# Seven-product (Winograd form of Strassen) up-projection for paired tiles in the second layer's first FFN

A Trainium2 kernel in Tile, reviewed for correctness before it was run.

## The reference

~~~python
import jax, jax.numpy as jnp
from jax import lax
import numpy as np
D_MODEL = 1024
BATCH = 1
SEQ = 256
DEPTH = 2
GRID_W = 64
CTX_LEN = 256
EPS = 1e-6
ROPE_BASE = 10000.0
N_MOD = 9
D_FF = 2816
RET_HEADS = 8
RET_QK_DIM = 64
RET_V_DIM = 128
RET_CHUNK = 128
RET_QK_WIDTH = RET_HEADS * RET_QK_DIM
RET_V_WIDTH = RET_HEADS * RET_V_DIM
RET_SCALE = RET_QK_DIM ** -0.5
MLA_HEADS = 8
MLA_Q_RANK = 384
MLA_KV_RANK = 256
MLA_NOPE_DIM = 64
MLA_ROPE_DIM = 32
MLA_V_DIM = 64
MLA_QK_DIM = MLA_NOPE_DIM + MLA_ROPE_DIM
MLA_OUT_WIDTH = MLA_HEADS * MLA_V_DIM
MLA_SCALE = MLA_QK_DIM ** -0.5
Q_BLOCK = 128
IN_PARTS = (
    ("ret_q", RET_QK_WIDTH),
    ("ret_k", RET_QK_WIDTH),
    ("ret_v", RET_V_WIDTH),
    ("ret_g", RET_V_WIDTH),
    ("mla_dq", MLA_Q_RANK),
    ("mla_dkv", MLA_KV_RANK),
    ("mla_kr", MLA_ROPE_DIM),
    ("gate_ret", D_MODEL),
    ("gate_mla", D_MODEL),
)
IN_WIDTH = 2 * RET_QK_WIDTH + 2 * RET_V_WIDTH + MLA_Q_RANK + MLA_KV_RANK + MLA_ROPE_DIM + 2 * D_MODEL
ALL_PARTS = ("ret_q", "ret_k", "ret_v", "ret_g", "mla_dq", "mla_dkv", "mla_kr", "gate_ret", "gate_mla")
CTX_KV_PARTS = ("ret_k", "ret_v", "mla_dkv", "mla_kr")
kernel_name = "hybrid_retention_mla_macaron_dit"
def rmsnorm(x, gain=None):
    xf = x.astype(jnp.float32)
    y = xf * lax.rsqrt(jnp.mean(xf * xf, axis=-1, keepdims=True) + EPS)
    if gain is not None:
        y = y * gain.astype(jnp.float32)
    return y.astype(x.dtype)
def modulate(h, shift, scale):
    return h * (1.0 + scale) + shift
def swiglu(h, w1, w3, w2):
    return (jax.nn.silu(h @ w1) * (h @ w3)) @ w2
def heads(t, dim):
    return t.reshape(t.shape[0], t.shape[1], -1, dim)
def flip(t):
    return jnp.flip(t, axis=1)
def axial_rope_tables(length, n_freq):
    rows = length // GRID_W
    row = jnp.repeat(jnp.arange(rows, dtype=jnp.float32), GRID_W)
    col = jnp.tile(jnp.arange(GRID_W, dtype=jnp.float32), rows)
    inv_freq = jnp.power(ROPE_BASE, -jnp.arange(n_freq, dtype=jnp.float32) / n_freq)
    ang_r = row[:, None] * inv_freq[None, :]
    ang_c = col[:, None] * inv_freq[None, :]
    return (jnp.cos(ang_r), jnp.sin(ang_r), jnp.cos(ang_c), jnp.sin(ang_c))
def _rotate(x, cos, sin):
    n = cos.shape[-1]
    x1, x2 = x[..., :n], x[..., n:]
    cos = cos[:, None, :]
    sin = sin[:, None, :]
    return jnp.concatenate([x1 * cos - x2 * sin, x2 * cos + x1 * sin], axis=-1)
def axial_rope(x, tables):
    cos_r, sin_r, cos_c, sin_c = tables
    half = x.shape[-1] // 2
    xf = x.astype(jnp.float32)
    out = jnp.concatenate([_rotate(xf[..., :half], cos_r, sin_r),
                           _rotate(xf[..., half:], cos_c, sin_c)], axis=-1)
    return out.astype(x.dtype)
def in_projection(h, w_in, names):
    offsets = {}
    start = 0
    for name, width in IN_PARTS:
        offsets[name] = (start, width)
        start += width
    w = jnp.concatenate([w_in[:, offsets[n][0]:offsets[n][0] + offsets[n][1]] for n in names], axis=1)
    y = h @ w
    out = {}
    pos = 0
    for n in names:
        width = offsets[n][1]
        out[n] = y[..., pos:pos + width]
        pos += width
    return out
def retention_chunkwise(q, k, v, log_g, state0):
    B, L, H, dk = q.shape
    dv = v.shape[-1]
    C = RET_CHUNK
    N = L // C
    q = q.astype(jnp.float32).reshape(B, N, C, H, dk)
    k = k.astype(jnp.float32).reshape(B, N, C, H, dk)
    v = v.astype(jnp.float32).reshape(B, N, C, H, dv)
    idx = jnp.arange(C, dtype=jnp.float32)
    diff = idx[:, None] - idx[None, :]
    decay_intra = jnp.where(diff >= 0, jnp.exp(log_g[:, None, None] * jnp.maximum(diff, 0.0)), 0.0)
    scores = jnp.einsum('bnihd,bnjhd->bnhij', q, k) * decay_intra
    o_intra = jnp.einsum('bnhij,bnjhe->bnihe', scores, v)
    k_dec = k * jnp.exp(log_g[None, :] * (C - 1.0 - idx)[:, None])[:, :, None]
    kv_chunk = jnp.einsum('bnjhd,bnjhe->nbhde', k_dec, v)
    chunk_decay = jnp.exp(log_g * C)[None, :, None, None]
    def step(state, kv_n):
        return chunk_decay * state + kv_n, state
    final_state, state_prev = lax.scan(step, state0, kv_chunk)
    q_dec = q * jnp.exp(log_g[None, :] * (idx + 1.0)[:, None])[:, :, None]
    o_cross = jnp.einsum('bnihd,nbhde->bnihe', q_dec, state_prev)
    return (o_intra + o_cross).reshape(B, L, H, dv), final_state
def decayed_state(k, v, log_g):
    L = k.shape[1]
    pos = jnp.arange(L, dtype=jnp.float32)
    w = jnp.exp(log_g[None, :] * (L - 1.0 - pos)[:, None])
    return jnp.einsum('blhd,lh,blhe->bhde', k.astype(jnp.float32), w, v.astype(jnp.float32))
def retention_output(o, g_raw, ret_gn, w_ret_out):
    B, L = o.shape[0], o.shape[1]
    mu = jnp.mean(o, axis=-1, keepdims=True)
    var = jnp.mean(jnp.square(o - mu), axis=-1, keepdims=True)
    n = ((o - mu) * lax.rsqrt(var + EPS)).reshape(B, L, RET_V_WIDTH) * ret_gn.astype(jnp.float32)
    return (jax.nn.silu(g_raw) * n.astype(g_raw.dtype)) @ w_ret_out
def ret_qk(t, rope):
    t = heads(t, RET_QK_DIM)
    return t if rope is None else axial_rope(t, rope)
def mla_queries(dq, q_norm, w_uq, rope):
    q = heads(rmsnorm(dq, q_norm) @ w_uq, MLA_QK_DIM)
    if rope is None:
        return q
    return jnp.concatenate([q[..., :MLA_NOPE_DIM], axial_rope(q[..., MLA_NOPE_DIM:], rope)], axis=-1)
def mla_keys_values(dkv, kr, kv_norm, w_ukv, rope):
    kv = heads(rmsnorm(dkv, kv_norm) @ w_ukv, MLA_NOPE_DIM + MLA_V_DIM)
    k_nope, v = kv[..., :MLA_NOPE_DIM], kv[..., MLA_NOPE_DIM:]
    k_rope = kr[:, :, None, :]
    if rope is not None:
        k_rope = axial_rope(k_rope, rope)
    k_rope = jnp.broadcast_to(k_rope, k_nope.shape[:-1] + (MLA_ROPE_DIM,))
    return jnp.concatenate([k_nope, k_rope], axis=-1), v
def softmax_attend(q, k, v):
    s = jnp.einsum('bqhd,bkhd->bhqk', q, k).astype(jnp.float32) * MLA_SCALE
    p = jax.nn.softmax(s, axis=-1).astype(v.dtype)
    return jnp.einsum('bhqk,bkhe->bqhe', p, v)
def blocked_attend(q, k, v):
    B, L, H, d = q.shape
    qb = q.reshape(B, L // Q_BLOCK, Q_BLOCK, H, d).transpose(1, 0, 2, 3, 4)
    o = lax.map(lambda blk: softmax_attend(blk, k, v), qb)
    return o.transpose(1, 0, 2, 3, 4).reshape(B, L, H, v.shape[-1])
def merge(ret_b, mla_b, gate_ret, gate_mla, w_o):
    return (jax.nn.sigmoid(gate_ret) * ret_b + jax.nn.sigmoid(gate_mla) * mla_b) @ w_o
def token_mixer(h_lat, h_ctx, w_in, ret_decay_fwd, ret_decay_bwd, ret_gn,
                mla_q_norm, mla_kv_norm, w_uq, w_ukv, w_ret_out, w_mla_out, w_o,
                ret_rope, mla_rope, need_ctx_out):
    B, L = h_lat.shape[0], h_lat.shape[1]
    log_g_f = -jnp.exp(ret_decay_fwd.astype(jnp.float32))
    log_g_b = -jnp.exp(ret_decay_bwd.astype(jnp.float32))
    pl = in_projection(h_lat, w_in, ALL_PARTS)
    pc = in_projection(h_ctx, w_in, ALL_PARTS if need_ctx_out else CTX_KV_PARTS)
    kc = ret_qk(pc["ret_k"], None) * RET_SCALE
    vc = heads(pc["ret_v"], RET_V_DIM)
    if need_ctx_out:
        zero_state = jnp.zeros((B, RET_HEADS, RET_QK_DIM, RET_V_DIM), jnp.float32)
        qc = ret_qk(pc["ret_q"], None)
        oc_f, sc_f = retention_chunkwise(qc, kc, vc, log_g_f, zero_state)
        oc_b, sc_b = retention_chunkwise(flip(qc), flip(kc), flip(vc), log_g_b, zero_state)
        ret_c = retention_output(oc_f + flip(oc_b), pc["ret_g"], ret_gn, w_ret_out)
    else:
        sc_f = decayed_state(kc, vc, log_g_f)
        sc_b = decayed_state(flip(kc), flip(vc), log_g_b)
    ql = ret_qk(pl["ret_q"], ret_rope)
    kl = ret_qk(pl["ret_k"], ret_rope) * RET_SCALE
    vl = heads(pl["ret_v"], RET_V_DIM)
    ol_f, _ = retention_chunkwise(ql, kl, vl, log_g_f, sc_f)
    ol_b, _ = retention_chunkwise(flip(ql), flip(kl), flip(vl), log_g_b, sc_b)
    ret_l = retention_output(ol_f + flip(ol_b), pl["ret_g"], ret_gn, w_ret_out)
    kc_m, vc_m = mla_keys_values(pc["mla_dkv"], pc["mla_kr"], mla_kv_norm, w_ukv, None)
    ql_m = mla_queries(pl["mla_dq"], mla_q_norm, w_uq, mla_rope)
    kl_m, vl_m = mla_keys_values(pl["mla_dkv"], pl["mla_kr"], mla_kv_norm, w_ukv, mla_rope)
    k_all = jnp.concatenate([kl_m, kc_m], axis=1)
    v_all = jnp.concatenate([vl_m, vc_m], axis=1)
    mla_l = blocked_attend(ql_m, k_all, v_all).reshape(B, L, MLA_OUT_WIDTH) @ w_mla_out
    out_lat = merge(ret_l, mla_l, pl["gate_ret"], pl["gate_mla"], w_o)
    if not need_ctx_out:
        return out_lat, None
    qc_m = mla_queries(pc["mla_dq"], mla_q_norm, w_uq, None)
    mla_c = softmax_attend(qc_m, kc_m, vc_m).reshape(B, h_ctx.shape[1], MLA_OUT_WIDTH) @ w_mla_out
    out_ctx = merge(ret_c, mla_c, pc["gate_ret"], pc["gate_mla"], w_o)
    return out_lat, out_ctx
def setup_inputs(seed: int = 0) -> dict:
    key = jax.random.key(seed)
    ks = jax.random.split(key, 32)
    f32 = jnp.float32
    def nrm(k, shape, scale):
        return jax.random.normal(k, shape, f32) * scale
    base_decay = jnp.log(-jnp.log1p(-jnp.power(2.0, -5.0 - jnp.arange(RET_HEADS, dtype=f32))))
    return {
        "x": nrm(ks[0], (BATCH, SEQ, D_MODEL), 1.0),
        "c": nrm(ks[1], (BATCH, D_MODEL), 1.0),
        "ctx": nrm(ks[2], (BATCH, CTX_LEN, D_MODEL), 1.0),
        "c_ctx": nrm(ks[3], (D_MODEL,), 1.0),
        "w_ada": nrm(ks[4], (DEPTH, D_MODEL, N_MOD * D_MODEL), 0.5 * D_MODEL ** -0.5),
        "b_ada": nrm(ks[5], (DEPTH, N_MOD * D_MODEL), 0.02),
        "ffn1_w1": nrm(ks[6], (DEPTH, D_MODEL, D_FF), D_MODEL ** -0.5),
        "ffn1_w3": nrm(ks[7], (DEPTH, D_MODEL, D_FF), D_MODEL ** -0.5),
        "ffn1_w2": nrm(ks[8], (DEPTH, D_FF, D_MODEL), D_FF ** -0.5),
        "ffn2_w1": nrm(ks[9], (DEPTH, D_MODEL, D_FF), D_MODEL ** -0.5),
        "ffn2_w3": nrm(ks[10], (DEPTH, D_MODEL, D_FF), D_MODEL ** -0.5),
        "ffn2_w2": nrm(ks[11], (DEPTH, D_FF, D_MODEL), D_FF ** -0.5),
        "w_in": nrm(ks[12], (DEPTH, D_MODEL, IN_WIDTH), D_MODEL ** -0.5),
        "ret_decay_fwd": base_decay[None, :] + nrm(ks[13], (DEPTH, RET_HEADS), 0.05),
        "ret_decay_bwd": base_decay[None, :] + nrm(ks[14], (DEPTH, RET_HEADS), 0.05),
        "ret_gn": 1.0 + nrm(ks[15], (DEPTH, RET_V_WIDTH), 0.05),
        "mla_q_norm": 1.0 + nrm(ks[16], (DEPTH, MLA_Q_RANK), 0.05),
        "mla_kv_norm": 1.0 + nrm(ks[17], (DEPTH, MLA_KV_RANK), 0.05),
        "w_uq": nrm(ks[18], (DEPTH, MLA_Q_RANK, MLA_HEADS * MLA_QK_DIM), MLA_Q_RANK ** -0.5),
        "w_ukv": nrm(ks[19], (DEPTH, MLA_KV_RANK, MLA_HEADS * (MLA_NOPE_DIM + MLA_V_DIM)), MLA_KV_RANK ** -0.5),
        "w_ret_out": nrm(ks[20], (DEPTH, RET_V_WIDTH, D_MODEL), RET_V_WIDTH ** -0.5),
        "w_mla_out": nrm(ks[21], (DEPTH, MLA_OUT_WIDTH, D_MODEL), MLA_OUT_WIDTH ** -0.5),
        "w_o": nrm(ks[22], (DEPTH, D_MODEL, D_MODEL), D_MODEL ** -0.5),
        "final_norm": 1.0 + nrm(ks[23], (D_MODEL,), 0.05),
    }
def reference(x, c, ctx, c_ctx, w_ada, b_ada, ffn1_w1, ffn1_w3, ffn1_w2,
              ffn2_w1, ffn2_w3, ffn2_w2, w_in, ret_decay_fwd, ret_decay_bwd, ret_gn,
              mla_q_norm, mla_kv_norm, w_uq, w_ukv, w_ret_out, w_mla_out, w_o, final_norm):
    seq_len = x.shape[1]
    ret_rope = axial_rope_tables(seq_len, RET_QK_DIM // 4)
    mla_rope = axial_rope_tables(seq_len, MLA_ROPE_DIM // 4)
    silu_c = jax.nn.silu(c)
    silu_cc = jax.nn.silu(c_ctx)
    xc = ctx
    for l in range(DEPTH):
        last = l == DEPTH - 1
        mod = (silu_c @ w_ada[l] + b_ada[l])[:, None, :]
        mod_c = (silu_cc @ w_ada[l] + b_ada[l])[None, None, :]
        sh1, sc1, g1, sh2, sc2, g2, sh3, sc3, g3 = jnp.split(mod, N_MOD, axis=-1)
        csh1, csc1, cg1, csh2, csc2, cg2, csh3, csc3, cg3 = jnp.split(mod_c, N_MOD, axis=-1)
        x = x + 0.5 * g1 * swiglu(modulate(rmsnorm(x), sh1, sc1), ffn1_w1[l], ffn1_w3[l], ffn1_w2[l])
        xc = xc + 0.5 * cg1 * swiglu(modulate(rmsnorm(xc), csh1, csc1), ffn1_w1[l], ffn1_w3[l], ffn1_w2[l])
        o_lat, o_ctx = token_mixer(
            modulate(rmsnorm(x), sh2, sc2), modulate(rmsnorm(xc), csh2, csc2),
            w_in[l], ret_decay_fwd[l], ret_decay_bwd[l], ret_gn[l],
            mla_q_norm[l], mla_kv_norm[l], w_uq[l], w_ukv[l],
            w_ret_out[l], w_mla_out[l], w_o[l], ret_rope, mla_rope, not last)
        x = x + g2 * o_lat
        x = x + 0.5 * g3 * swiglu(modulate(rmsnorm(x), sh3, sc3), ffn2_w1[l], ffn2_w3[l], ffn2_w2[l])
        if not last:
            xc = xc + cg2 * o_ctx
            xc = xc + 0.5 * cg3 * swiglu(modulate(rmsnorm(xc), csh3, csc3), ffn2_w1[l], ffn2_w3[l], ffn2_w2[l])
    return rmsnorm(x, final_norm)
_drawn_inputs = setup_inputs
def setup_inputs(seed=0):
    import zlib
    import numpy as np
    out = dict(_drawn_inputs(seed))
    spreads = {}
    factors = {'ret_gn': 7.01, 'mla_q_norm': 8.0, 'mla_kv_norm': 8.0}
    for name, (base, spread) in spreads.items():
        noise = np.random.default_rng([zlib.crc32(name.encode()), seed]).standard_normal(out[name].shape)
        drawn = base * np.exp(spread * noise) if base else spread * noise
        out[name] = __import__('jax').numpy.asarray(drawn.astype(out[name].dtype))
    for name, factor in factors.items():
        out[name] = (out[name] * factor).astype(out[name].dtype)
    return out
~~~

## The kernel before

This version passed the check below.

Parts that the change does not touch are left out, as marked.

~~~python
import bisect
import heapq
import math
from collections import deque
from contextlib import ExitStack, contextmanager
import concourse.bass as bass
import concourse.tile as tile
from concourse import mybir
from concourse.masks import make_identity
from concourse._compat import with_exitstack
F32 = mybir.dt.float32
F32R = mybir.dt.float32r
AF = mybir.ActivationFunctionType
ALU = mybir.AluOpType
AX = mybir.AxisListType
P = 128
KD = 8
LAT = 256
TOK = 512
NL = 2
NM = 22
EPS = 1e-6
PARTS = ((0,6),(6,14),(14,22))
RET_SCALE = 0.125
MLA_SCALE = 96.0 ** -0.5
ROPE_Q = (2, 1, 3, 0)
ZERO_Q = (3, 0, 2, 1)
SH1, SC1, G1, SH2, SC2, G2, SH3, SC3, G3 = range(9)
LOOK_DMA = 4
LOOK_SPLIT = 4
N_RAW = 4
N_HL = 4
N_T = 51
N_U = 14
N_MM = 4
N_TAIL = 3
N_WARM = 20
N_PE_ADA = 5
N_KEEP = 20
URGENT = 1000
N_FIRST = 2
N_RQ = (1,3)
N_EARLY = 2
EARLY_FILL = .8
FILL = (2,0,0,.5)
LATE = 200
HOLD = .1
POOL_K = (1,4,6)
class Pair:
    def __init__(self, hi, lo):
        self.hi, self.lo = hi, lo
class Halves:
    def __init__(self, *parts):
        self.parts = parts
    def __getitem__(self, key):
        rows, cols = key
        i, c = divmod(cols.start, TOK)
        return self.parts[i][rows, c:c + cols.stop - cols.start]
class Buffer:
    def __init__(self, kind, width, dt, tile=None):
        self.kind, self.width, self.dt, self.tile = kind, width, dt, tile
        self.slot, self.left, self.first = None, 0, None
        self.wrote, self.read = [], []
    def view(self, n, **dims):
        v = View(self, [], [P, self.width], [1], 0, P, 0)
        v = v[:, :n]
        if dims:
            names = " ".join(dims)
            v = v.rearrange(f"p ({names}) -> p {names}", **dims)
        return v
class View:
    def __init__(self, buf, path, shape, strides, p0, p1, c0):
        self.buf, self.path, self.shape, self.strides = buf, path, shape, strides
        self.p0, self.p1, self.c0 = p0, p1, c0
        self.c1 = c0 + 1 + sum((n - 1) * s for n, s in zip(shape[1:], strides))
    def __getitem__(self, key):
        key = key if isinstance(key, tuple) else (key,)
        p0, p1, c0 = self.p0, self.p1, self.c0
        shape, strides = [], []
        for d, n in enumerate(self.shape):
            k = key[d] if d < len(key) else slice(None)
            a, b = (k, k + 1) if isinstance(k, int) else k.indices(n)[:2]
            if d == 0:
                p0, p1 = p0 + a, p0 + b
                shape.append(b - a)
                continue
            c0 += a * self.strides[d - 1]
            if not isinstance(k, int):
                shape.append(b - a)
                strides.append(self.strides[d - 1])
        return View(self.buf, self.path + [lambda t: t[key]], shape, strides, p0, p1, c0)
    def rearrange(self, pattern, **sizes):
        left, right = (s.strip() for s in pattern.split("->"))
        dims, at, group = {}, 0, None
        for word in left.replace("(", " ( ").replace(")", " ) ").split():
            if word == "(":
                group = []
            elif word == ")":
                n, stride = self.shape[at], self.strides[at - 1]
                known = math.prod(sizes.get(g, 1) for g in group)
                for g in reversed(group):
                    size = sizes.get(g, n // known)
                    dims[g] = (size, stride)
                    stride *= size
                group, at = None, at + 1
            elif group is not None:
                group.append(word)
            else:
                dims[word] = (self.shape[at], self.strides[at - 1] if at else None)
                at += 1
        order = [dims[w] for w in right.split()]
        return View(self.buf, self.path + [lambda t: t.rearrange(pattern, **sizes)], [n for n, _ in order],
                    [s for _, s in order[1:]], self.p0, self.p1, self.c0)
    def unsqueeze(self, d):
        return View(self.buf, self.path + [lambda t: t.unsqueeze(d)], self.shape[:d] + [1] + self.shape[d:],
                    self.strides[:d - 1] + [0] + self.strides[d - 1:], self.p0, self.p1, self.c0)
    def to_broadcast(self, shape):
        strides = [s if n == m else 0 for n, m, s in zip(self.shape[1:], shape[1:], self.strides)]
        return View(self.buf, self.path + [lambda t: t.to_broadcast(shape)], list(shape), strides, self.p0, self.p1, self.c0)
    def overlaps(self, o):
        return self.p0 < o.p1 and o.p0 < self.p1 and self.c0 < o.c1 and o.c0 < self.c1
    def covers(self, o):
        return self.p0 <= o.p0 and o.p1 <= self.p1 and self.c0 <= o.c0 and o.c1 <= self.c1
    def get(self):
        t = self.buf.tile
        for f in self.path:
            t = f(t)
        return t
class Node:
    __slots__ = ("calls", "engine", "cost", "table", "port", "moved", "prio", "index", "waits", "after", "bufs", "new", "ready", "start", "end")
    def __init__(self, engine, prio, index):
        self.engine, self.prio, self.index = engine, prio, index
        self.calls, self.cost, self.table, self.port, self.moved = [], 0.0, None, False, 0.0
        self.waits, self.after, self.bufs, self.new = set(), [], {}, []
        self.ready, self.start, self.end = 0.0, None, None
class Plan:
    LAG = {"SP": 910.0, "PE": 197.0, "ACT": 131.0, "DVE": 131.0, "POOL": 75.0}
    LAG_TO = {"PE": 275.0, "POOL": 158.0}
    TABLE = 1283.0
    LONG, FAR, HOLD = 500.0, 1000, HOLD
    COLD = 7000.0
    FIRST, ISSUE, LATENCY, RATE = 2000.0, 560.0, 2000.0, 380.0
    def __init__(self, tc):
        self.tc = tc
        self.nodes, self.kinds = [], {}
        self.block, self.shift, self.held = None, 0, []
    def slots(self, kind, pool, count, width):
        self.kinds[kind] = (pool, count, width)
    def new(self, kind, n, dt=F32, **dims):
        return Buffer(kind, self.kinds[kind][2], dt).view(n, **dims)
    @contextmanager
    def together(self):
        self.block = False
        yield
        self.block = None
    @contextmanager
    def ahead(self, n):
        self.shift += n
        yield
        self.shift -= n
    @contextmanager
    def behind(self, node):
        self.held.append(node)
        yield
        self.held.pop()
    def add(self, engine, call, args, kwargs, writes, reads, cost, table, port):
        if self.block:
            node = self.block
        else:
            node = Node(engine, len(self.nodes) - self.shift, len(self.nodes))
            self.nodes.append(node)
            node.waits.update(self.held)
# ... lines 173 to 196 left out
    def order(self):
        nodes, engines = self.nodes, sorted({n.engine for n in self.nodes})
        left = {}
        for n in nodes:
            left[n] = len(n.waits)
            for w in n.waits:
                w.after.append(n)
# ... lines 204 to 302 left out
    def emit(self):
        resolve = lambda v: v.get() if isinstance(v, View) else v
        done = self.order()
        with self.tc.manual_schedule():
            for n in done:
                for b in n.new:
                    pool, _, width = self.kinds[b.kind]
                    tag = f"{b.kind}{b.slot}"
                    b.tile = pool.tile([P, width], b.dt, tag=tag, name=tag)
# ... lines 312 to 314 left out
class Engine:
# ... lines 316 to 339 left out
    def cost(self, method, out, reads, kwargs):
# ... lines 341 to 367 left out
        if method == "reciprocal":
            return 65.0 + 6.25 * n
        double = method in ("tensor_copy", "tensor_scalar") and not psum
        return 64.0 + (0.53 if double else 1.052) * n + 63.0 * pointers
@with_exitstack
def kernel_body(
    ctx: ExitStack,
    tc: tile.TileContext,
    xT: bass.AP,
# ... lines 377 to 398 left out
):
    nc = tc.nc
    plan = Plan(tc)
    sp, act, dve, pool, pe = (Engine(plan, n, e) for n, e in (
        ("SP", nc.sync), ("ACT", nc.scalar), ("DVE", nc.vector), ("POOL", nc.gpsimd), ("PE", nc.tensor)))
    cp = ctx.enter_context(tc.tile_pool(name="cp", bufs=1))
    tp = ctx.enter_context(tc.tile_pool(name="tp", bufs=1))
    pp = ctx.enter_context(tc.tile_pool(name="pp", bufs=1, space=bass.MemoryType.PSUM))
    for kind, p, count, width in (
        ("raw", tp, N_RAW, 1024), ("wh", tp, N_HL, 1024), ("wl", tp, N_HL, 1024), ("t", tp, N_T, TOK), ("u", tp, N_U, LAT),
        ("s", tp, 48, 8), ("m", pp, N_MM, TOK), ("a", pp, 8 - N_MM, TOK),
    ):
        plan.slots(kind, p, count, width)
    def C(shape, name, dt=F32, init=None):
        t = cp.tile(list(shape), dt, tag=name, name=name)
        if init is not None:
            init(t)
        strides = [math.prod(shape[d + 1:]) for d in range(1, len(shape))]
        return View(Buffer(None, 0, dt, t), [], list(shape), strides, 0, P, 0)
    def T(n=TOK, dt=F32, **dims):
        return plan.new("t", n, dt, **dims)
    def U(n=LAT, **dims):
        return plan.new("u", n, **dims)
    def SM(n, **dims):
        return plan.new("s", n, **dims)
    def PM(n=TOK, **dims):
        return plan.new("m", n, **dims)
    def PA(n=TOK, **dims):
        return plan.new("a", n, **dims)
    sm = C([P, 226], "sm")
    sp.dma_start(out=sm, in_=small)
# ... lines 430 to 440 left out
    cs = C([P, KD, 32], "cs", init=lambda t: nc.gpsimd.memset(t, 0.0))
    act.activation(cs[:, :, 0:2], cT, AF.Silu)
    ident = C([P, P], "ident", init=lambda t: make_identity(nc, t))
    ones = C([P, P], "ones", init=lambda t: nc.gpsimd.memset(t, 1.0))
# ... lines 445 to 450 left out
    gnh = C([P, 2, 8], "gnh")
    cst = C([P, 1924], "cst")
    rc, rs_ = cst[:, 0:256], cst[:, 256:512]
    mc, ms_ = cst[:, 512:768], cst[:, 768:1024]
    DIFF = cst[:, 1024:1408]
    QPOS = cst[:, 1408:1920].rearrange("p (f t) -> p f t", f=2)
    KPOS = cst[:, 1920:1924].rearrange("p (t f) -> p t f", t=2)
    def late_consts():
        sp.dma_start(out=cst, in_=consts)
    def decays():
        act.activation(nlg, decT, AF.Exp)
        dve.tensor_scalar(out=lg, in0=nlg, scalar1=-1.0, scalar2=None, op0=ALU.mult)
        v = lg.rearrange("p (l f j e) -> p l f j e", l=2, f=2, e=2)
        for e in range(2):
            rows = slice(64 * e, 64 * e + 64)
            dve.tensor_copy(out=lgp[rows], in_=v[rows, :, :, :, e])
        v = lg.rearrange("p (l f h) -> p l f h", l=2, f=2)
        for t in range(2):
            for f in range(2):
                dve.tensor_scalar(out=kdec[:, :, t, :, f], in0=v[:, :, f, :], scalar1=KPOS[:, t, f:f + 1], scalar2=None,
                                  op0=ALU.mult)
        act.activation(kdec, kdec, AF.Exp)
        dve.tensor_scalar(out=gnh, in0=gnT, scalar1=0.5, scalar2=None, op0=ALU.mult)
    mods = {(l, m): C([P, KD, 2], f"mod{l}_{m}") for l in range(NL) for m in range(9)}
    steps = []
    def step(fn, *chunks):
        steps.append((chunks, fn))
    def split_w(raw, n, kind):
        if kind == "raw":
            return raw
        if kind == "t":
            hi, lo = Halves(T(dt=F32R), T(dt=F32R)), Halves(T(dt=F32R), T(dt=F32R))
            for i in range(2):
                r = raw[:, i * TOK:(i + 1) * TOK]
                act.copy(out=hi.parts[i], in_=r)
                dve.tensor_tensor(out=lo.parts[i], in0=r, in1=hi.parts[i], op=ALU.subtract)
        else:
            hi, lo = plan.new("wh", n, F32R), plan.new("wl", n, F32R)
            act.copy(out=hi, in_=raw)
            if kind == "d":
                act.activation(lo, raw, AF.Copy, scale=-1.0)
                pool.dma_start(out=lo, in_=raw, accum_op=ALU.add)
            else:
                dve.tensor_tensor(out=lo, in0=raw, in1=hi, op=ALU.subtract)
        return Pair(hi, lo)
    def run_steps():
        flat = [c for ch, _ in steps for c in ch]
        raws, ready = [], []
        def dma_to(n):
            for ap, size, _ in flat[len(raws):n]:
                raws.append(plan.new("raw", size))
                sp.dma_start(out=raws[-1], in_=ap)
        def split_to(n):
            dma_to(n)
            for i in range(len(ready), min(n, len(flat))):
                ready.append(split_w(raws[i], flat[i][1], flat[i][2]))
        at = 0
        for i, (ch, fn) in enumerate(steps):
            if i:
                dma_to(at + len(ch) + LOOK_DMA)
                split_to(at + len(ch) + LOOK_SPLIT)
            at += len(ch)
            fn(*ready[at - len(ch):at])
    def mm3(ps, W, X, ks, t0, t1, first=True, last=True):
        n = len(ks)
        for i, (wi, xi) in enumerate(ks):
            wh, wl = W.hi[:, wi * P:(wi + 1) * P], W.lo[:, wi * P:(wi + 1) * P]
            xh, xl = X[xi].hi[:, t0:t1], X[xi].lo[:, t0:t1]
            with plan.together():
                pe.matmul(ps, lhsT=wh, rhs=xh, start=(first and i == 0), stop=False)
                pe.matmul(ps, lhsT=wl, rhs=xh, start=False, stop=False)
                pe.matmul(ps, lhsT=wh, rhs=xl, start=False, stop=(last and i == n - 1))
    def kk(n, off=0, xoff=0):
        return [(off + i, xoff + i) for i in range(n)]
    def new_pair():
        return Pair(T(dt=F32R), T(dt=F32R))
    def split_x(src, n, hi_copy=None):
        p = new_pair()
        (hi_copy or act.copy)(out=p.hi[:, :n], in_=src)
        dve.tensor_tensor(out=p.lo[:, :n], in0=src, in1=p.hi[:, :n], op=ALU.subtract)
        return p
    class Norm:
        def __init__(self, n_tiles, apart=False):
            self.n, self.left, self.apart = n_tiles, n_tiles, apart
            self.acc, self.ms, self.bc, self.last = {}, {}, {}, {}
        def add(self, src, a, b):
            self.left -= 1
            for t in range(a, b, LAT):
                o = t % LAT
                n = min(LAT, b - t)
                sq = U(n)
                node = act.activation(sq, src[:, t:t + n], AF.Square)
                if self.apart and not self.left:
                    self.last[t - o] = sq
                elif o == 0 and t - o not in self.acc:
                    assert n == LAT
                    self.acc[t - o] = sq
                else:
                    acc = self.acc[t - o][:, o:o + n]
                    dve.tensor_tensor(out=acc, in0=acc, in1=sq, op=ALU.add)
            return node
        def stats(self, a, n):
            c, o = n // P, a % LAT
            acc = self.acc[a - o]
            st = PA(c)
            accs = [acc, self.last.pop(a)] if self.apart else [acc]
            for i in range(c):
                for n, acc in enumerate(accs):
                    pe.matmul(st[:, i:i + 1], lhsT=acc[:, o + i * P:o + (i + 1) * P], rhs=ones[:, 0:1], start=(n == 0),
                              stop=(n == len(accs) - 1))
            ms, rstd = SM(c), SM(c)
            dve.tensor_scalar(out=ms, in0=st, scalar1=1.0 / (P * self.n), scalar2=EPS, op0=ALU.mult, op1=ALU.add)
            pool.tensor_tensor(out=rstd, in0=ms, in1=mhalf[:, 0:c], op=ALU.pow)
            self.ms[a] = rstd
        def spread(self, a, n):
            rstd = self.ms.pop(a)
            bc = self.bc[a] = PA(n)
            with plan.together():
                for i in range(n // P):
                    pe.matmul(bc[:, i * P:(i + 1) * P], lhsT=rstd[:, i:i + 1].to_broadcast([P, P]), rhs=ident, start=True,
                              stop=True)
        def finish(self, a, n=LAT):
            if a not in self.bc:
                if a not in self.ms:
                    self.stats(a, n)
                self.spread(a, n)
            return self.bc.pop(a)
    def make_h(y, pair, l, m_sh, k, a):
        j = a // LAT
        sh, sc = mods[l, m_sh], mods[l, m_sh + 1]
        h = U()
        act.activation(pair.hi[:, a:a + LAT], y, AF.Identity, bias=sh[:, k, j:j + 1], scale=sc[:, k, j:j + 1])
        e, f = (dve, pool) if k % 2 else (pool, dve)
        e.tensor_scalar(out=h[:, :], in0=y, scalar1=sc[:, k, j:j + 1], scalar2=sh[:, k, j:j + 1], op0=ALU.mult, op1=ALU.add)
        f.tensor_tensor(out=pair.lo[:, a:a + LAT], in0=h[:, :], in1=pair.hi[:, a:a + LAT], op=ALU.subtract)
    def modulated(nrm, H, l, m_sh, a, n):
        bc = nrm.finish(a, n)
        j = a // LAT
        sh, sc = mods[l, m_sh], mods[l, m_sh + 1]
        t = slice(a, a + n)
        for k in range(KD):
            u, p = U(n), H[k]
# ... lines 593 to 595 left out
            if k in POOL_K:
                act.activation(u, u, AF.Identity, bias=shift)
                pool.tensor_tensor(out=p.lo[:, t], in0=u, in1=p.hi[:, t], op=ALU.subtract)
            else:
                dve.scalar_tensor_tensor(out=p.lo[:, t], in0=u, scalar=shift, in1=p.hi[:, t], op0=ALU.add, op1=ALU.subtract)
    def finish_mod(t, m):
        if m in (SC1, SC2, SC3):
# ... lines 603 to 605 left out
    def ada_steps(l, m):
        t = mods[l, m]
        both = l < NL - 1 or m <= G1 or m in (SH2, SC2)
        sums = []
        def add(b):
            def f(raw):
                if b == 0:
                    sums.append(SM(8))
                    if both:
                        sums.append(SM(8))
                with plan.ahead(-LATE):
                    dve.scalar_tensor_tensor(out=junk, in0=raw, scalar=1.0, in1=crow[:, 0:1024], op0=ALU.mult, op1=ALU.mult,
                                             accum_out=sums[0][:, b:b + 1])
# ... lines 619 to 622 left out
        def fin():
            for i, v in enumerate(sums):
                dve.tensor_tensor(out=t[:, :, i], in0=v, in1=bT[:, l, m, :], op=ALU.add)
                finish_mod(t[:, :, i], m)
            sums.clear()
        return [([(w_ada[l, m, b], 1024, "raw")], add(b)) for b in range(KD)] + [((), fin)]
    def last_gate():
# ... lines 630 to 636 left out
        def f():
            ps = PA(LAT)
            for k in range(KD):
                with plan.together():
                    for g in range(4):
                        r = raw[k, g // 2]
                        pe.matmul(ps[32 * g:32 * g + 32, :], lhsT=cs[:, k, :], rhs=r[:, LAT * (g % 2):LAT * (g % 2 + 1)],
                                  start=(k == 0), stop=(k == KD - 1), tile_position=(0, 32 * g))
            sb = U()
            act.copy(out=sb, in_=ps)
            tr = PA(LAT)
            for j in range(2):
                pe.transpose(tr[:, j * P:(j + 1) * P], sb[:, j * P:(j + 1) * P], ident)
            t = mods[l, m]
            src = tr.rearrange("p (j g r) -> p g j r", j=2, r=32)[:, :, :, 0:2]
            bias = bT[:, l, m, :].rearrange("p (g j) -> p g j", j=2).unsqueeze(3).to_broadcast([P, 4, 2, 2])
            dve.tensor_tensor(out=t.rearrange("p (g j) i -> p g j i", j=2), in0=src, in1=bias, op=ALU.add)
            finish_mod(t, m)
        return load, f
    ada_queue = deque()
    ada_credit = [0]
    def ada_step():
        s = ada_queue.popleft()[1]
        ada_credit[0] -= len(s[0])
        steps.append(s)
    def ada_fill(n=1):
        ada_credit[0] += n
        while ada_queue and len(ada_queue[0][1][0]) <= ada_credit[0]:
            ada_step()
    def ada_flush(l, m):
        while ada_queue and ada_queue[0][0] <= (l, m):
            ada_step()
        ada_credit[0] = max(ada_credit[0], 0)
    parts = [(l, m) for l in range(NL) for m in range(9)][2:-1]
    for part in parts:
        for s in ada_steps(*part):
            ada_queue.append((part, s))
    load_last_gate, last_gate_step = last_gate()
    def chunk(ap, n=1024, kind="w"):
        return (ap, n, kind)
    def update_x(nrm, l, m_g, m, ps, a, b):
        g = mods[l, m_g]
        for t in range(a, b, LAT):
            j, n = t // LAT, min(LAT, b - t)
# ... lines 681 to 683 left out
            )
        if nrm is not None:
            nrm.add(x[m], a, b)
    def tail(Ws, X, ks, nrm, l, m_g, n_tok):
        n = n_tok // 2
        for a in (0, n):
            for i, W in enumerate(Ws):
                m = KD - len(Ws) + i
                ps = PM(n)
                mm3(ps, W, X, ks, a, a + n)
                with plan.ahead(URGENT):
                    update_x(nrm, l, m_g, m, ps, a, a + n)
            if a == 0:
                with plan.ahead(URGENT):
                    nrm.stats(a, n)
                    nrm.spread(a, n)
    def staggered(nrm, H, l, m_sh, n_tok, groups):
        n = LAT
        for a in range(0, n_tok, n):
            with plan.ahead(URGENT):
                modulated(nrm, H, l, m_sh, a, n)
                if a == 0 and n_tok > n:
                    nrm.stats(n, n)
                    nrm.spread(n, n)
            t = slice(a, a + n)
            for Ws, limit, done in groups:
                if a >= limit:
                    continue
                ps = [PM(n) for _ in Ws]
                for k in range(KD):
                    with plan.together():
                        for p, W in zip(ps, Ws):
                            pe.matmul(p, lhsT=W.hi[:, k * P:(k + 1) * P], rhs=H[k].hi[:, t], start=(k == 0), stop=False)
                            pe.matmul(p, lhsT=W.lo[:, k * P:(k + 1) * P], rhs=H[k].hi[:, t], start=False, stop=False)
                for k in range(KD):
                    with plan.together():
                        for p, W in zip(ps, Ws):
                            pe.matmul(p, lhsT=W.hi[:, k * P:(k + 1) * P], rhs=H[k].lo[:, t], start=False, stop=(k == KD - 1))
                done(ps, a, a + n)
    def gate_tile(G, ps1, ps3, m, a, b):
        n = b - a
        s = T()
        act.activation(s[:, :n], ps1[:, :n], AF.Silu)
        dve.tensor_tensor(out=s[:, :n], in0=s[:, :n], in1=ps3[:, :n], op=ALU.mult)
        if m not in G:
            G[m] = new_pair()
        g = G[m]
        dve.tensor_copy(out=g.hi[:, a:b], in_=s[:, :n])
        dve.tensor_tensor(out=g.lo[:, a:b], in0=s[:, :n], in1=g.hi[:, a:b], op=ALU.subtract)
    def ffn(l, w1, w3, w2, m_sh, m_g, nrm_in, nrm_out, n_tok, n_next, fill, pre=None):
        box = {}
        G = {}
        def first(*Ws):
            box["h"] = H = [new_pair() for _ in range(KD)]
            groups = []
            for m in range(N_FIRST):
                groups.append((Ws[2 * m:2 * m + 2], n_tok, lambda ps, a, b, m=m: gate_tile(G, *ps, m, a, b)))
            staggered(nrm_in, H, l, m_sh, n_tok, groups)
        def up(m):
            def f(A, B):
                if "h" not in box:
                    box["h"] = pre["h"]
                    G.update(pre["G"])
                    pre.clear()
                ps1, ps3 = PM(), PM()
                mm3(ps1[:, :n_tok], A, box["h"], kk(KD), 0, n_tok)
                mm3(ps3[:, :n_tok], B, box["h"], kk(KD), 0, n_tok)
                if m == NM - 1:
                    box.clear()
                gate_tile(G, ps1, ps3, m, 0, n_tok)
            return f
        def down(m, k0, k1, nrm, a, b, done):
            def f(W):
                ps = PM(b - a)
                mm3(ps[:, :], W, G, kk(k1 - k0, 0, k0), a, b)
                if done:
                    for k in range(k0, k1):
                        del G[k]
                update_x(nrm, l, m_g, m, ps, a, b)
            return f
        def down_tail(k0, k1):
            def f(*Ws):
                tail(Ws, G, kk(k1 - k0, 0, k0), nrm_out, l, m_g, n_tok)
                for k in range(k0, k1):
                    del G[k]
            return f
        at = until = 0
        for pi, (k0, k1) in enumerate(PARTS):
            if pre and pi == 1:
                step(late_consts)
            until = max(until, k1 + (N_EARLY if pre and pi == 0 else 0))
            for m in range(at, until):
                if pre and m < NS:
                    continue
                if m >= N_FIRST or pre:
                    step(up(m), chunk(w1[l, m]), chunk(w3[l, m]))
                elif m == 0:
                    step(first, *[chunk(w[l, i], kind="t" if i else "w") for i in range(N_FIRST) for w in (w1, w3)])
                ada_fill(EARLY_FILL if pre and pi == 0 else FILL[0])
            at = until
            if pi == 0:
                ada_flush(l, m_g)
            if pi == len(PARTS) - 1:
                ada_flush(*((l, SC2) if m_g == G1 else (l + 1, SC1)))
            n = (k1 - k0) * P
            last = pi == len(PARTS) - 1
            n_tail = N_TAIL if last and n_tok > LAT else 0
            for m in range(KD - n_tail):
                nrm = nrm_out if last else None
                step(down(m, k0, k1, nrm, 0, n_tok, m == KD - 1), chunk(w2[l, m, :, k0 * P:k1 * P], n))
                if m % 2 == 0 and not last:
                    ada_fill(FILL[0])
            if n_tail:
                step(down_tail(k0, k1), *[chunk(w2[l, m, :, k0 * P:k1 * P], n) for m in range(KD - n_tail, KD)])
    RMASK = [(i + 16) % 32 for i in range(32)]
    MMASK = [(i // 16) * 16 + (i % 16 + 8) % 16 for i in range(32)]
    def rope(src, cos, sin, mask):
        sh = U()
        dve.stream_shuffle(out=sh[:, :], in_=src, mask=mask)
        a = U()
        pool.tensor_tensor(out=a[:, :], in0=src, in1=cos, op=ALU.mult)
        dve.tensor_tensor(out=sh[:, :], in0=sh[:, :], in1=sin, op=ALU.mult)
        return a, sh
    def mixer(l, nrm_in, nrm_out, full):
        NQ = TOK if full else LAT
        box = {}
        off = {}
        o = 0
        for nm, cnt in (("dkv", 2), ("kr", 1), ("dq", 3), ("q", 4), ("k", 4), ("g", 8), ("gr", 8), ("gm", 8)):
            off[nm] = o
            o += cnt
        def W(nm, i, kind="w"):
            return chunk(w_m[l, off[nm] + i], kind=kind)
        nkv, nq = Norm(2), Norm(3)
        low = {}
        def low_evac(nm, i, ps, a, b, nrm):
            if (nm, i) not in low:
                low[nm, i] = T()
            t = low[nm, i]
            act.copy(out=t[:, a:b], in_=ps)
            nrm.add(t, a, b)
        def first(*Ws):
            box["h"] = H = [new_pair() for _ in range(KD)]
            def done(nm, nrm):
                def f(ps, a, b):
                    for i in range(2):
                        low_evac(nm, i, ps[i], a, b, nrm)
                return f
            groups = [(Ws[0:2], TOK, done("dkv", nkv))]
            if N_FIRST > 1:
                groups.append((Ws[2:4], NQ, done("dq", nq)))
            staggered(nrm_in, H, l, SH2, TOK, groups)
        def dq(i):
            def f(w):
                ps = PM(NQ)
                mm3(ps[:, :], w, box["h"], kk(KD), 0, NQ)
                low_evac("dq", i, ps[:, :], 0, NQ, nq)
            return f
        KT, QT = {}, {}
        def kr_step(w):
            ps = PM()
            mm3(ps, w, box["h"], kk(KD), 0, TOK)
            kr = T()
            act.copy(out=kr[:, :], in_=ps[:, :])
            a, b = rope(kr[:, 0:LAT], mc, ms_, MMASK)
            box["mix"] = dve.tensor_tensor(out=kr[:, 0:LAT], in0=a[:, :], in1=b[:, :], op=ALU.add)
            if full:
                with plan.behind(box["mix"]):
                    decays()
            for h in range(8):
                KT[h] = T()
                QT[h] = T()
                z = 32 * ZERO_Q[h % 4]
                pool.memset(KT[h][z:z + 32, :], 0.0)
                pool.memset(QT[h][z:z + 32, :], 0.0)
                r = 32 * ROPE_Q[h % 4]
                (act.copy if h % 2 else dve.tensor_copy)(out=KT[h][r:r + 32, :], in_=kr[r:r + 32, :])
        def low_norm(nm, nrm, gain, n, ntok):
            res = [new_pair() for _ in range(n)]
            for a in range(0, ntok, LAT):
                bc = nrm.finish(a)
                for i in range(n):
                    t = U()
                    dve.scalar_tensor_tensor(
                        out=t[:, :], in0=low[nm, i][:, a:a + LAT], scalar=gain[:, l, i:i + 1], in1=bc[:, :],
                        op0=ALU.mult, op1=ALU.mult)
                    act.copy(out=res[i].hi[:, a:a + LAT], in_=t[:, :])
                    dve.tensor_tensor(out=res[i].lo[:, a:a + LAT], in0=t[:, :], in1=res[i].hi[:, a:a + LAT], op=ALU.subtract)
            for i in range(n):
                del low[nm, i]
# ... lines 874 to 878 left out
        def uk_step(w):
            for j in range(4):
                ps = PM()
                mm3(ps[:, :], w, box["kvn"], kk(2, 2 * j), 0, TOK)
                act.copy(out=KT[2 * j][0:64, :], in_=ps[0:64, :])
                act.copy(out=KT[2 * j + 1][64:128, :], in_=ps[64:128, :])
        VM = {}
        def uv_step(w):
            kvn = box.pop("kvn")
            for t in range(4):
                ps = PM()
                ts = slice(t * P, (t + 1) * P)
                for i in range(2):
                    X, s = kvn[i], slice(i * 512, (i + 1) * 512)
                    pe.matmul(ps[:, :], lhsT=X.hi[:, ts], rhs=w.hi[:, s], start=(i == 0), stop=False)
                    pe.matmul(ps[:, :], lhsT=X.lo[:, ts], rhs=w.hi[:, s], start=False, stop=False)
                    pe.matmul(ps[:, :], lhsT=X.hi[:, ts], rhs=w.lo[:, s], start=False, stop=(i == 1))
                VM[t] = T()
                act.copy(out=VM[t][:, :], in_=ps[:, :])
        def uq_step(c):
            kinds = ((("r", 0), ("n", 0)), (("n", 1), ("r", 1)), (("n", 2), ("n", 3)))[c]
            def f(w):
                for i, (kind, j) in enumerate(kinds):
                    ps = PM()
                    mm3(ps[:, :NQ], w, box["qn"], kk(3, 3 * i), 0, NQ)
                    if kind == "n":
                        act.copy(out=QT[2 * j][0:64, :NQ], in_=ps[0:64, :NQ])
                        dve.tensor_copy(out=QT[2 * j + 1][64:128, :NQ], in_=ps[64:128, :NQ])
                    else:
                        s = T()
                        act.copy(out=s[:, :NQ], in_=ps[:, :NQ])
                        a, b = rope(s[:, 0:LAT], mc, ms_, MMASK)
                        for h in range(4 * j, 4 * j + 4):
                            r = slice(32 * ROPE_Q[h % 4], 32 * ROPE_Q[h % 4] + 32)
                            dve.tensor_tensor(out=QT[h][r, 0:LAT], in0=a[r, :], in1=b[r, :], op=ALU.add)
                            if full:
                                act.copy(out=QT[h][r, LAT:TOK], in_=s[r, LAT:TOK])
                if c == 2:
                    del box["qn"]
            return f
        RQ, RK, RV, SG = {}, {}, {}, {}
        def rqk(D, i, n, scale):
            def f(w):
                ps = PM()
# ... lines 923 to 928 left out
        def rv(n, c):
            def f(w):
                if c == 0:
                    box["rv"] = [PM() for _ in range(4)]
                H = box["h"]
# ... lines 934 to 956 left out
        SS, PT, MO = {}, {}, {}
        NTQ = NQ // P
        QK = {}
# ... lines 960 to 963 left out
        def mla_scores(h):
            def f():
                Q, K = QK.pop(h)
# ... lines 967 to 1020 left out
        DL, QD, S, O, R = {}, {}, {}, {}, {}
# ... lines 1022 to 1039 left out
        KS, QS = {}, {}
# ... lines 1041 to 1060 left out
        def ret_state(j):
# ... lines 1062 to 1081 left out
            return f
        def scores(ps, h, k0, q0):
            hi, lo = QS[h]
            with plan.together():
# ... lines 1086 to 1160 left out
        MG = {}
        def gate(nm, m, done=False):
            def f(w):
                ps = PM()
# ... lines 1165 to 1276 left out
    NS = 3
    pre = {"h": None, "G": {}}
    def start():
# ... lines 1280 to 1325 left out
        H = [None] * KD
# ... lines 1327 to 1410 left out
def _constants(np):
    f = np.float32
    def tables(n):
        row = np.repeat(np.arange(4, dtype=f), 64)
        col = np.tile(np.arange(64, dtype=f), 4)
# ... lines 1416 to 1423 left out
        return np.tile(np.concatenate(cos), (reps, 1)), np.tile(np.concatenate(sin), (reps, 1))
# ... lines 1425 to 1430 left out
def _arrays(inp, np):
    g = {k: np.asarray(v) for k, v in inp.items()}
    def mtiles(w):
        L, K, M = w.shape
# ... lines 1435 to 1481 left out
_ORDER = ["xT", "small", "consts", "w_ada0", "w_ada", "w_ada1", "c_row", "w13", "w1a", "w3a", "w2a", "w1b", "w3b", "w2b", "w_m", "w_v",
          "w_uq", "w_uk", "w_uv", "w_ro", "w_mo", "w_o"]
def kernel(**inputs):
# ... lines 1485 to 1492 left out
    for name in _ORDER:
        a = laid[name]
        arrays[f"in_{name}_dram"] = a
        args.append(nc.dram_tensor(f"in_{name}_dram", a.shape, _mybir.dt.from_np(a.dtype), kind="ExternalInput").ap())
    args.append(nc.dram_tensor("out_0_dram", (8, 128, 256), _mybir.dt.float32, kind="ExternalOutput").ap())
# ... lines 1498 to 1503 left out
~~~

## The change

The change cuts TensorE work in the first feed-forward block of layer 1. Two output tiles are taken together as a 2×2 block product over (two tiles) × (two halves of K) × (latent, context), computed with Winograd's seven products instead of eight. Weight sums S1 to S4 are formed and split into hi/lo halves in `split_pair`, and activation sums T1 to T4 are formed once in `blocks`. Partial products stay in three PSUM tiles, and the last two products of each pair are deferred into the next pair so that PE does not wait on the other engines.

~~~diff
--- before.py
+++ after.py
@@ -20,8 +20,9 @@
 NL = 2
 NM = 22
 EPS = 1e-6
 PARTS = ((0,6),(6,14),(14,22))
+PAIRED = {(1, 2): ((0, 4), (4, 10), (10, 16), (16, 22))}
 RET_SCALE = 0.125
 MLA_SCALE = 96.0 ** -0.5
 ROPE_Q = (2, 1, 3, 0)
 ZERO_Q = (3, 0, 2, 1)
@@ -37,8 +38,9 @@
 N_WARM = 20
 N_PE_ADA = 5
 N_KEEP = 20
 URGENT = 1000
+S_DMA = True
 N_FIRST = 2
 N_RQ = (1,3)
 N_EARLY = 2
 EARLY_FILL = .8
@@ -492,8 +494,32 @@
                 pool.dma_start(out=lo, in_=raw, accum_op=ALU.add)
             else:
                 dve.tensor_tensor(out=lo, in0=raw, in1=hi, op=ALU.subtract)
         return Pair(hi, lo)
+    def halves(src, hi, lo, by_dma=False):
+        act.copy(out=hi, in_=src)
+        if by_dma:
+            act.activation(lo, src, AF.Copy, scale=-1.0)
+            pool.dma_start(out=lo, in_=src, accum_op=ALU.add)
+        else:
+            dve.tensor_tensor(out=lo, in0=src, in1=hi, op=ALU.subtract)
+        return Pair(hi, lo)
+    def split_pair(r0, r1):
+        a11, a12, a21, a22 = r0[:, 0:TOK], r0[:, TOK:2 * TOK], r1[:, 0:TOK], r1[:, TOK:2 * TOK]
+        s1, s2, s3, s4 = T(), T(), T(), T()
+        pool.tensor_tensor(out=s1, in0=a21, in1=a22, op=ALU.add)
+        dve.tensor_tensor(out=s2, in0=s1, in1=a11, op=ALU.subtract)
+        W = {}
+        hi, lo = plan.new("wh", 1024, F32R), plan.new("wl", 1024, F32R)
+        W["s2"] = halves(s2, hi[:, 0:TOK], lo[:, 0:TOK])
+        pool.tensor_tensor(out=s3, in0=a11, in1=a21, op=ALU.subtract)
+        W["s1"] = halves(s1, hi[:, TOK:], lo[:, TOK:])
+        dve.tensor_tensor(out=s4, in0=a12, in1=s2, op=ALU.subtract)
+        hi, lo = plan.new("wh", 1024, F32R), plan.new("wl", 1024, F32R)
+        W["s3"] = halves(s3, hi[:, 0:TOK], lo[:, 0:TOK], S_DMA)
+        W["s4"] = halves(s4, hi[:, TOK:], lo[:, TOK:], S_DMA)
+        W["a22"] = halves(a22, T(dt=F32R), T(dt=F32R))
+        return W
     def run_steps():
         flat = [c for ch, _ in steps for c in ch]
         raws, ready = [], []
         def dma_to(n):
@@ -502,9 +528,10 @@
                 sp.dma_start(out=raws[-1], in_=ap)
         def split_to(n):
             dma_to(n)
             for i in range(len(ready), min(n, len(flat))):
-                ready.append(split_w(raws[i], flat[i][1], flat[i][2]))
+                kind = flat[i][2]
+                ready.append(split_pair(raws[i - 1], raws[i]) if kind == "p" else split_w(raws[i], flat[i][1], kind))
         at = 0
         for i, (ch, fn) in enumerate(steps):
             if i:
                 dma_to(at + len(ch) + LOOK_DMA)
@@ -751,8 +778,111 @@
                 if m == NM - 1:
                     box.clear()
                 gate_tile(G, ps1, ps3, m, 0, n_tok)
             return f
+        B, pend, gated = {}, [], {}
+        def blocks():
+            H = box["h"]
+            q = KD // 2
+            lat, ctx = slice(0, LAT), slice(LAT, TOK)
+            tiles = {n: [new_pair() for _ in range(q // 2)] for n in ("t2", "t3", "t4")}
+            def part(n, k):
+                p, c = tiles[n][k // 2], slice(LAT * (k % 2), LAT * (k % 2) + LAT)
+                return Pair(p.hi[:, c], p.lo[:, c])
+            sub, add = ALU.subtract, ALU.add
+            t1 = []
+            for k in range(q):
+                b11, b12 = Pair(H[k].hi[:, lat], H[k].lo[:, lat]), Pair(H[k].hi[:, ctx], H[k].lo[:, ctx])
+                b21, b22 = Pair(H[q + k].hi[:, lat], H[q + k].lo[:, lat]), Pair(H[q + k].hi[:, ctx], H[q + k].lo[:, ctx])
+                e, f, g, h = U(), U(), U(), U()
+                pool.tensor_tensor(out=e, in0=b12.hi, in1=b11.hi, op=sub)
+                dve.tensor_tensor(out=f, in0=b12.lo, in1=b11.lo, op=sub)
+                dve.tensor_tensor(out=e, in0=e, in1=f, op=add)
+                t1.append(e)
+                pool.tensor_tensor(out=g, in0=b22.hi, in1=b12.hi, op=sub)
+                dve.tensor_tensor(out=f, in0=b22.lo, in1=b12.lo, op=sub)
+                dve.tensor_tensor(out=g, in0=g, in1=f, op=add)
+                halves(g, part("t3", k).hi, part("t3", k).lo)
+                dve.tensor_tensor(out=h, in0=b22.hi, in1=e, op=sub)
+                dve.tensor_tensor(out=h, in0=h, in1=b22.lo, op=add)
+                halves(h, part("t2", k).hi, part("t2", k).lo)
+                dve.tensor_tensor(out=f, in0=b21.hi, in1=h, op=sub)
+                dve.tensor_tensor(out=f, in0=f, in1=b21.lo, op=add)
+                halves(f, part("t4", k).hi, part("t4", k).lo)
+            for k in range(q):
+                halves(t1[k], H[k].hi[:, ctx], H[k].lo[:, ctx])
+            B["b11"] = B["t1"] = B["b21"] = B["b22"] = None
+            B["b11"] = [Pair(H[k].hi[:, lat], H[k].lo[:, lat]) for k in range(q)]
+            B["t1"] = [Pair(H[k].hi[:, ctx], H[k].lo[:, ctx]) for k in range(q)]
+            B["b21"] = [Pair(H[q + k].hi[:, lat], H[q + k].lo[:, lat]) for k in range(q)]
+            B["b22"] = [Pair(H[q + k].hi[:, ctx], H[q + k].lo[:, ctx]) for k in range(q)]
+            for n in tiles:
+                B[n] = [part(n, k) for k in range(q)]
+        def product(ps, W, off, X, first):
+            for i, x in enumerate(X):
+                w = slice(off + i * P, off + (i + 1) * P)
+                with plan.together():
+                    pe.matmul(ps, lhsT=W.hi[:, w], rhs=x.hi, start=(first and i == 0), stop=False, skip_group_check=True)
+                    pe.matmul(ps, lhsT=W.lo[:, w], rhs=x.hi, start=False, stop=False, skip_group_check=True)
+                    pe.matmul(ps, lhsT=W.hi[:, w], rhs=x.lo, start=False, stop=(i == len(X) - 1), skip_group_check=True)
+        def out_block(j, m, c, v):
+            t = slice(c * LAT, (c + 1) * LAT)
+            if j == 0:
+                if v.buf.kind == "a":
+                    s = U()
+                else:
+                    s = v
+                act.activation(s, v, AF.Silu)
+                gated[m, c] = s
+                return
+            s = gated.pop((m, c))
+            dve.tensor_tensor(out=s, in0=s, in1=v, op=ALU.mult)
+            if m not in G:
+                G[m] = new_pair()
+            g = G[m]
+            act.copy(out=g.hi[:, t], in_=s)
+            dve.tensor_tensor(out=g.lo[:, t], in0=s, in1=g.hi[:, t], op=ALU.subtract)
+        def flush():
+            for f in pend:
+                f()
+            pend.clear()
+        def pair(j, m):
+            def f(A, S):
+                c1, pa, pb = PA(LAT), PM(LAT), PM(LAT)
+                product(c1, A, 0, B["b11"], True)
+                s1, u2, u4, c22 = U(), U(), U(), U()
+                with plan.ahead(URGENT):
+                    act.copy(out=s1, in_=c1)
+                product(pa, S["s2"], 0, B["t2"], True)
+                with plan.ahead(URGENT):
+                    dve.tensor_tensor(out=u2, in0=s1, in1=pa, op=ALU.add)
+                if pend:
+                    pend.pop(0)()
+                product(c1, A, TOK, B["b21"], False)
+                with plan.ahead(URGENT):
+                    out_block(j, m, 0, c1)
+                if pend:
+                    pend.pop(0)()
+                product(pb, S["s3"], 0, B["t3"], True)
+                product(pa, S["s1"], 0, B["t1"], False)
+                with plan.ahead(URGENT):
+                    dve.tensor_tensor(out=u4, in0=s1, in1=pa, op=ALU.add)
+                    dve.tensor_tensor(out=c22, in0=u4, in1=pb, op=ALU.add)
+                    out_block(j, m + 1, 1, c22)
+                def third():
+                    product(pa, S["s4"], 0, B["b22"], False)
+                    with plan.ahead(URGENT):
+                        dve.tensor_tensor(out=u4, in0=u4, in1=pa, op=ALU.add)
+                        out_block(j, m, 1, u4)
+                def fourth():
+                    product(pb, S["a22"], 0, B["t4"], False)
+                    with plan.ahead(URGENT):
+                        dve.tensor_tensor(out=u2, in0=u2, in1=pb, op=ALU.add)
+                        out_block(j, m + 1, 0, u2)
+                pend.extend([third, fourth])
+                if j and m == NM - 2:
+                    box.clear()
+            return f
         def down(m, k0, k1, nrm, a, b, done):
             def f(W):
                 ps = PM(b - a)
                 mm3(ps[:, :], W, G, kk(k1 - k0, 0, k0), a, b)
@@ -767,27 +897,35 @@
                 for k in range(k0, k1):
                     del G[k]
             return f
         at = until = 0
-        for pi, (k0, k1) in enumerate(PARTS):
+        paired = (l, m_g) in PAIRED
+        parts = PAIRED.get((l, m_g), PARTS)
+        for pi, (k0, k1) in enumerate(parts):
             if pre and pi == 1:
                 step(late_consts)
             until = max(until, k1 + (N_EARLY if pre and pi == 0 else 0))
             for m in range(at, until):
                 if pre and m < NS:
                     continue
-                if m >= N_FIRST or pre:
+                if paired and pi:
+                    if (m - k0) % 2 == 0:
+                        for j, w in enumerate((w1, w3)):
+                            step(pair(j, m), chunk(w[l, m]), chunk(w[l, m + 1], kind="p"))
+                elif m >= N_FIRST or pre:
                     step(up(m), chunk(w1[l, m]), chunk(w3[l, m]))
                 elif m == 0:
                     step(first, *[chunk(w[l, i], kind="t" if i else "w") for i in range(N_FIRST) for w in (w1, w3)])
                 ada_fill(EARLY_FILL if pre and pi == 0 else FILL[0])
             at = until
+            if paired:
+                step(flush if pi else blocks)
             if pi == 0:
                 ada_flush(l, m_g)
-            if pi == len(PARTS) - 1:
+            if pi == len(parts) - 1:
                 ada_flush(*((l, SC2) if m_g == G1 else (l + 1, SC1)))
             n = (k1 - k0) * P
-            last = pi == len(PARTS) - 1
+            last = pi == len(parts) - 1
             n_tail = N_TAIL if last and n_tok > LAT else 0
             for m in range(KD - n_tail):
                 nrm = nrm_out if last else None
                 step(down(m, k0, k1, nrm, 0, n_tok, m == KD - 1), chunk(w2[l, m, :, k0 * P:k1 * P], n))
~~~

## The check

The check is the build for the chip, then a run in the instruction-level simulator with its race detector on. The run must end, and the outputs must be finite and agree with the reference within bounds. The ways it can end:

A. it passes
B. a data race: two accesses to the same memory (SBUF, PSUM or DRAM) that nothing orders, a PSUM bank conflict among them
C. a semaphore race: a wait that different increments can meet, or an increment or clear that is not ordered with a wait and can change what the wait sees
D. deadlock or hang: instructions wait on each other for ever, whether the build finds the cycle, the simulator stops, or the run times out
E. NaN or inf turns up in an output or on the way
F. wrong values: finite, but they differ from the reference by more than the check allows
G. a read of memory that was never written or still holds another tile's data, or an access out of bounds
H. the build refuses the kernel: no space, an operand or instruction that the hardware rules do not allow, or a check of the builder such as low-precision accumulation
I. the chip stops the program with an error

## The review, before the run

**Algebra of the operands.** `r0` holds a11 and a12 (tile m, K halves), and `r1` holds a21 and a22 (tile m+1).
- `split_pair` gives s1=a21+a22, s2=s1−a11, s3=a11−a21, s4=a12−s2, as in Winograd's form.
- `blocks` gives t1=b12−b11, t3=b22−b12, t2=b22−t1, and "t4"=b21−t2. The last is the negated T4, so its product is added.
- With P1=a11·b11, P2=a12·b21, P3=s4·b22, P4'=a22·(b21−t2), P5=s1·t1, P6=s2·t2, P7=s3·t3, the required outputs are:
  - C11=P1+P2
  - C12=P1+P6+P5+P3
  - C21=P1+P6+P7+P4'
  - C22=P1+P6+P5+P7

**PSUM contents in `pair`, step by step.** `product(..., False)` sets `start` nowhere, so it adds to what the bank holds. The Trainium skill's PSUM page says `last_mm` has no effect, and that a matmul without `first_mm` adds where the written bit is set.
- `c1`=P1 is copied to `s1`; later `c1`=P1+P2, which is C11. Correct.
- `pa`=P6, so `u2`=P1+P6. Correct.
- `pb`=P7.
- `pa` then takes P5 with `False`, so `pa`=P6+P5 and `u4 = s1 + pa`=P1+P6+P5. `c22 = u4 + pb`=C22. Correct.
- `fourth`: `pb`=P7+P4', and `u2 + pb`=P1+P6+P7+P4'=C21. Correct, because `u2` does not yet hold P7.
- `third`: `product(pa, S["s4"], 0, B["b22"], False)` makes `pa`=P6+P5+P3. Then `dve.tensor_tensor(out=u4, in0=u4, in1=pa, op=ALU.add)` adds this to a `u4` that already holds P6+P5. The result is P1+2(P6+P5)+P3, not C12. The line needs `in0=s1`, or a fresh group for P3.

If accumulation did not continue after `stop=True`, C11 would lose P1, so the code is wrong under that reading too.

**Size of the error.** The excess is P5+P6. With unit activations and weights of variance 1/1024, P5 alone has variance about 512·2·2/1024 = 2, and P6 about 512·3·3/1024 = 4.5. The true output has variance about 1.

The excess hits tile m (even, 4 to 20, nine of 22 tiles) on the context tokens, in both the `w1` and the `w3` product. Those feed `G`, the down projection and the context stream. Layer 1's mixer reads that stream for its retention state and MLA keys and values, so the latent output changes by far more than rounding. Everything stays finite.

**Other places checked.**
- PSUM slots: `pa` and `pb` of one pair live into the next, so at most four "m" tiles are needed against `N_MM`=4. `third` and `fourth` run before the new `pb` is first written. Each tile is one bank, so no other `start=True` clears its bits.
- `wh`/`wl`: A', s2/s1', s3/s4' and the old s3/s4 make four, equal to `N_HL`. The old s3/s4 is freed by `third`, which needs nothing from the new s3/s4.
- "t" slots are tight: H 16, T blocks 12, G 12, leaving 11 for s1 to s4 and a22. Whether look-ahead can starve G depends on `order()`, which is not shown. This is the main build risk.
- "u" slots: about ten live at the worst, against 14.
- Overwriting `H[k].hi[:, ctx]` with T1 comes after all reads of b12 in `blocks` and after the tile 0–3 matmuls in program order. The plan records overlapping reads and writes per view.
- `halves(..., S_DMA)`: ACT writes −src rounded, then the Pool DMA adds src. This is the existing "d" path; the two halves of `lo` are disjoint bytes.
- DVE operands: no instruction takes two PSUM inputs.
- Step plumbing: the two chunks of a pair are adjacent in `flat`, so `raws[i - 1]` is the right tile. The `gated` keys are all set before the j=1 pop. `flush` empties `pend` before the down steps.

**Least trusted place:** the `u4` addition in `third`.

A 0.02, B 0.01, C 0.01, D 0.04, E 0.01, F 0.87, G 0.01, H 0.03, I 0.00.

Forecast: F

## The result

The version gave wrong values.

~~~text
output 0 (1, 256, 1024): relative error 2.721e-01 (under 2e-2 is asked for); farthest at (0, 15, 95): -0.7241335511207581 for 3.2440528869628906
~~~

## The repair

A later version passed the same check. Against the failing version:

~~~diff
--- before.py
+++ after.py
@@ -865,20 +865,20 @@
                 product(pb, S["s3"], 0, B["t3"], True)
                 product(pa, S["s1"], 0, B["t1"], False)
                 with plan.ahead(URGENT):
                     dve.tensor_tensor(out=u4, in0=s1, in1=pa, op=ALU.add)
                     dve.tensor_tensor(out=c22, in0=u4, in1=pb, op=ALU.add)
                     out_block(j, m + 1, 1, c22)
                 def third():
                     product(pa, S["s4"], 0, B["b22"], False)
                     with plan.ahead(URGENT):
-                        dve.tensor_tensor(out=u4, in0=u4, in1=pa, op=ALU.add)
-                        out_block(j, m, 1, u4)
+                        dve.tensor_tensor(out=s1, in0=s1, in1=pa, op=ALU.add)
+                        out_block(j, m, 1, s1)
                 def fourth():
                     product(pb, S["a22"], 0, B["t4"], False)
                     with plan.ahead(URGENT):
                         dve.tensor_tensor(out=u2, in0=u2, in1=pb, op=ALU.add)
                         out_block(j, m + 1, 0, u2)
                 pend.extend([third, fourth])
                 if j and m == NM - 2:
                     box.clear()
             return f
~~~

## Why

**The fault.** In `pair`, the bank `pa` is a running sum. It is written three times and never restarted after its first group:

- `product(pa, S["s2"], 0, B["t2"], True)` leaves `pa` = P6.
- `product(pa, S["s1"], 0, B["t1"], False)` leaves `pa` = P6+P5.
- `product(pa, S["s4"], 0, B["b22"], False)`, inside `third`, leaves `pa` = P6+P5+P3.

Between the second and third products, `dve.tensor_tensor(out=u4, in0=s1, in1=pa, op=ALU.add)` sets `u4` = P1+P6+P5. After the third, the failing line is `dve.tensor_tensor(out=u4, in0=u4, in1=pa, op=ALU.add)`. It adds the whole bank, not only the new product, so `u4` = P1+2(P6+P5)+P3. The wanted block is C12 = P1+P6+P5+P3.

Written out in blocks, the excess P5+P6 is (a21+a22−a11)·b22 + a11·(b12−b11). For independent unit activations and weights of variance 1/1024, its variance is 512·(3+2)/1024 = 2.5. C12 itself, a11·b12 + a12·b22, has variance 1.

**How it reaches the output.**
- `out_block(j, m, 1, u4)` stores the bad block as column block 1, the context tokens, of tile m.
- `PAIRED` is keyed `(1, 2)`, and `G1` is 2, so this is the first FFN of layer 1. Its parts after the first give m = 4, 6, …, 20: nine tiles, for both `w1` (j=0) and `w3` (j=1).
- Through `G` and the down projection the error enters the context stream.
- In the last layer the reference still takes context keys and values from that stream, for retention and MLA, and both feed the latent output.
- The latent blocks C11 and C21 of this FFN are correct, so the latent tokens get the error only through the mixer.

Everything stays finite, which fits the message `relative error 2.721e-01 (under 2e-2 is asked for)`.

**The repair.** Two lines change inside `third`:
- `dve.tensor_tensor(out=s1, in0=s1, in1=pa, op=ALU.add)` starts from P1 alone, so P6+P5 enters once. `s1` = P1+P6+P5+P3 = C12. This is the cure.
- `out_block(j, m, 1, s1)` hands on the tile that now holds the sum. It is needed because the result has moved. `s1` is a "u" tile, so `out_block` handles it as it did `u4`.

Overwriting `s1` is safe. Its other readers, the lines that form `u2` and the first `u4`, come earlier in the code and read `pa` before the product that `third` adds to it, and `u4` is still needed for `c22`. The diff touches nothing else, so the weight sums, `blocks`, the DMA split, slot counts and step order all pass as they stood.

**Not settled.** No run shows intermediate tiles, so the share of 2.721e-01 that came through retention and through MLA is unknown. The variances above are estimates, not measurements.

## On a chip

Yes: a chip would give the same wrong sum, because the doubling lies in the arithmetic of the DVE add and not in timing or in a checker's rule. This rests on the code and on the Trainium skill's PSUM page, by which a matmul without `first_mm` adds where the written bit is set; no chip run is shown.

## The review in hindsight

The review was right. The deciding step was to write down the contents of `pa`, `pb`, `c1`, `u2` and `u4` after each product and compare the four final sums with Winograd's formulas. That set the correct `fourth` beside the wrong `third`: `u2` held P1+P6, neither of which is in `pb`, while `u4` already held P6+P5 when the whole of `pa` was added again. Its proposed `in0=s1` is what the repair does.

One small flaw is in the size estimate. It gave the variances of P5 and P6 as 2 and 4.5 side by side. The two products share operands and have covariance −2, so their sum has variance 2.5. The conclusion is unchanged, since that still exceeds the block's own variance of about 1.

The build risk it left open, the tight "t" slots, did not come about: the failing version ran to the comparison, and the repaired version passed with those allocations unchanged.

## What to carry to other kernels

When partial products are kept in an accumulating PSUM bank and also copied out midway, write down what the bank and each SBUF copy hold after every matmul group. Before a later add combines the bank with a copy, check that the copy contains none of the terms already in that bank, unless the formula counts them twice. Do this for every output block of a fast-multiplication scheme separately, because three correct blocks say nothing about the fourth.
